# Transformer layer: two attention branches, gated feed-forward, gated embedding, final norm

A Trainium2 kernel in Tile, and a series of changes to it. Each change is traced through the code, then its result is given.

The kernel runs one transformer layer on 256 tokens in two tiles of 128, splitting each float32 operand of its weight products into a rounded `hi` and a remainder `lo` so that three matmuls replace one. Most weight chunks stream through three-slot `raw`, `hi` and `lo` tags: the sync queue loads, the scalar engine rounds, the vector engine subtracts. Projection groups g1 to g4 accumulate in four `acc` banks, while transposes, scores and value products use four `aux` banks. The tensor engine keeps its traced order, and `tick` inserts attention steps between projection pieces; the other engines are mostly scheduled by readiness under tracked dependences. The output projection begins before the attention pools close; its rest, the feed-forward block, embedding gate and final normalisation follow.

## The inputs

The reference program's inputs, by name, type and shape:

~~~text
x: float32 [1, 256, 1024]
p: float32 [1, 1, 256, 256]
g_attn: float32 [1, 1024]
w_in: float32 [1, 1024, 2500]
g_idx_k: float32 [1, 64]
w_out: float32 [1, 1024, 1024]
g_ffn: float32 [1, 1024]
w_gate: float32 [1, 1024, 2816]
w_up: float32 [1, 1024, 2816]
w_down: float32 [1, 2816, 1024]
g_ple: float32 [1, 1024]
w_ple_gate: float32 [1, 1024, 1024]
w_ple_proj: float32 [1, 256, 1024]
g_final: float32 [1024]
~~~

## The kernel

This version passes the check below.

~~~python
from contextlib import ExitStack
import concourse.bass as bass
import concourse.tile as tile
from concourse import mybir
from concourse.masks import make_identity
from concourse._compat import with_exitstack
F32 = mybir.dt.float32
F32R = mybir.dt.float32r
BF16 = mybir.dt.bfloat16
I32 = mybir.dt.int32
AF = mybir.ActivationFunctionType
ALU = mybir.AluOpType
AX = mybir.AxisListType
P = 128
D = 1024
KD = D // P
NT = 2
DFF = 2816
KF = DFF // P
NQ = 512
EPS = 1e-6
BIG = 1e30
NEG = -3.0e38
SENT = -3.3e38
TOPK = 64
LOOK = 3
WARM = 36
NS = 2
W0 = 452
AW = 1 + 256 + W0
URG = 100
IN_GROUPS = [(512, 964), (964, 1476), (1476, 1988), (1988, 2500), (0, 512)]
FF_BLOCKS = [(b * NQ, min(NQ, DFF - b * NQ)) for b in range((DFF + NQ - 1) // NQ)]
def _chunks():
    out = []
    order = [(1, k, 1) for k in range(NS)] + [(1, k, 2) for k in range(NS, KD, 2)]
    order += [(g, k, 4) for g in range(2, 5) for k in (0, 4)]
    out += [(f"g{g}", k, nk, IN_GROUPS[g][1] - IN_GROUPS[g][0], "w_in", IN_GROUPS[g][0]) for g, k, nk in order]
    out.append(("pp", 0, 2, D, "w_ple_proj", 0))
    out += [("wo", k0, 2, D, "w_out", 0) for k0 in (4, 6, 0, 2)]
    for b, (f0, fw) in enumerate(FF_BLOCKS):
        out += [(f"f{b}_{j}", k0, 4, fw, w, f0) for j, w in enumerate(("w_gate", "w_up")) for k0 in (0, 4)]
    out += [("wd", k0, 2, D, "w_down", 0) for k0 in range(0, KF, 2)]
    out += [(f"pg{c}", k0, 4, NQ, "w_ple_gate", c * NQ) for c in range(2) for k0 in (0, 4)]
    return out
CHUNKS = _chunks()
@with_exitstack
def layer_kernel(
    ctx: ExitStack,
    tc: tile.TileContext,
    xa: bass.AP,
    x: bass.AP,
    pT: bass.AP,
    w: bass.AP,
    g_k: bass.AP,
    g_ffn: bass.AP,
    g_ple: bass.AP,
    g_fin: bass.AP,
    cs: bass.AP,
    out: bass.AP,
):
    nc = tc.nc
    ctx.enter_context(tc.manual_schedule(engines={mybir.EngineType.PE}))
    cst = ctx.enter_context(tc.tile_pool(name="cst", bufs=1))
    wp = ctx.enter_context(tc.tile_pool(name="wp", bufs=3))
    act = ctx.enter_context(tc.tile_pool(name="act", bufs=1))
    sm = ctx.enter_context(tc.tile_pool(name="sm", bufs=2))
    ps_acc = ctx.enter_context(tc.tile_pool(name="ps_acc", bufs=4, space=bass.MemoryType.PSUM))
    ps_aux = ctx.enter_context(tc.tile_pool(name="ps_aux", bufs=4, space=bass.MemoryType.PSUM))
    def acc(name):
        return ps_acc.tile([P, NQ], F32, tag="acc", name=name)
    def aux(name):
        return ps_aux.tile([P, NQ], F32, tag="aux", name=name)
    chunks, off = [], 0
    for kind, k0, nk, width, _, _ in CHUNKS:
        n = P * nk * width
        chunks.append((kind, k0, w[off : off + n].rearrange("(p n) -> p n", p=P), nk, width))
        off += n
    index = {(c[0], c[1]): i for i, c in enumerate(chunks)}
    ready = {}
    state = {"hi": 0, "lo": 0}
    tiles = {}
    def load(upto):
        while state["hi"] <= min(upto, len(chunks) - 1):
            i = state["hi"]
            kind, k0, src, nk, cw = chunks[i]
            n = nk * cw
            if nk == 1:
                raw = a2.tile([P, n], F32, tag="pr", name=f"raw{i}", bufs=4)
            else:
                raw = wp.tile([P, 2048], F32, tag="raw", name=f"raw{i}")
            nc.sync.dma_start(raw[:, :n], src)
            if i == len(chunks) - 1:
                hi = state["ff"].tile([P, 2048], F32R, tag="hidH", name=f"hi{i}", bufs=1)
            elif nk == 1:
                hi = a2.tile([P, n], F32R, tag="rt2", name=f"hi{i}")
            else:
                hi = wp.tile([P, 2048], F32R, tag="hi", name=f"hi{i}")
            step = cw * max(1, min(nk, 1024 // cw))
            for o in range(0, n, step):
                nc.scalar.copy(hi[:, o : o + step], raw[:, o : o + step])
            tiles[i] = (raw, hi)
            state["hi"] += 1
    def split(upto):
        load(upto)
        while state["lo"] <= min(upto, len(chunks) - 1):
            i = state["lo"]
            kind, k0, src, nk, cw = chunks[i]
            n = nk * cw
            raw, hi = tiles.pop(i)
            if i == len(chunks) - 1:
                lo = state["ff"].tile([P, 2048], F32R, tag="hidL", name=f"lo{i}", bufs=1)
            elif nk == 1:
                lo = a2.tile([P, n], F32R, tag="r0", name=f"lo{i}")
            else:
                lo = wp.tile([P, 2048], F32R, tag="lo", name=f"lo{i}")
            step = cw * max(1, min(nk, 1024 // cw))
            for o in range(0, n, step):
                e = o + step
                nc.vector.tensor_tensor(
                    lo[:, o:e], raw[:, o:e], hi[:, o:e].bitcast(F32), op=ALU.subtract
                )
            ready[i] = (
                hi[:, :n].rearrange("p (k w) -> p k w", k=nk),
                lo[:, :n].rearrange("p (k w) -> p k w", k=nk),
            )
            state["lo"] += 1
    def need(kind, k0):
        i = index[(kind, k0)]
        load(i + LOOK)
        split(i)
        return ready[i]
    def mm3(ps, aH, aL, wH, wL, start, stop):
        nc.tensor.matmul(ps, aH, wH, start=start, stop=False)
        nc.tensor.matmul(ps, aH, wL, start=False, stop=False)
        nc.tensor.matmul(ps, aL, wH, start=False, stop=stop)
    def urgent():
        return tc.high_priority(offset=URG)
    def tsl(t):
        return slice(t * P, (t + 1) * P)
    def rsqrt(m, n, name):
        y = sm.tile([P, n], F32, tag=f"rs_y{n}", name=f"{name}_y", bufs=6)
        i = sm.tile([P, n], I32, tag=f"rs_i{n}", name=f"{name}_i")
        a = sm.tile([P, n], F32, tag=f"rs_a{n}", name=f"{name}_a")
        h = sm.tile([P, n], F32, tag=f"rs_h{n}", name=f"{name}_h")
        nc.vector.tensor_scalar(i, m.bitcast(I32), 1, None, op0=ALU.arith_shift_right)
        nc.vector.tensor_scalar(y.bitcast(I32), i, -1.0, float(0x5F3759DF), op0=ALU.mult, op1=ALU.add)
        nc.vector.tensor_scalar(h, m, -0.5, None, op0=ALU.mult)
        for _ in range(3):
            if n == 1:
                nc.vector.scalar_tensor_tensor(a, y, h, y, op0=ALU.mult, op1=ALU.mult)
            else:
                nc.vector.tensor_tensor(a, y, y, op=ALU.mult)
                nc.vector.tensor_tensor(a, a, h, op=ALU.mult)
            nc.vector.scalar_tensor_tensor(y, a, 1.5, y, op0=ALU.add, op1=ALU.mult)
        return y
    actx = ExitStack()
    at = actx.enter_context(tc.tile_pool(name="at", bufs=1))
    a2 = actx.enter_context(tc.tile_pool(name="a2", bufs=2))
    wz = wp.tile([P, P], BF16, tag="pTr", name="wz", bufs=1)
    nc.vector.memset(wz, 0.0)
    wps = aux("warm")
    for i in range(WARM):
        nc.tensor.matmul(wps[:, :P], wz, wz, start=i == 0, stop=i == WARM - 1)
    XH = act.tile([P, KD, 256], F32R, tag="XH", name="XH")
    XL = act.tile([P, KD, 256], F32R, tag="XL", name="XL")
    g0 = {}
    pair = {}
    def load_a(k):
        if k < NS:
            raw = a2.tile([P, AW], F32, tag="pT", name=f"a{k}", bufs=2)
            hi = a2.tile([P, W0], F32R, tag="lg", name=f"ahi{k}")
            lo = a2.tile([P, W0], F32R, tag="rel", name=f"alo{k}")
        else:
            if k % 2 == 0:
                pair["raw"] = wp.tile([P, 2048], F32, tag="raw", name=f"a{k}")
                pair["hi"] = wp.tile([P, 2048], F32R, tag="hi", name=f"ahi{k}")
                pair["lo"] = wp.tile([P, 2048], F32R, tag="lo", name=f"alo{k}")
            j = k % 2
            raw = pair["raw"][:, j * AW : (j + 1) * AW]
            hi = pair["hi"][:, j * W0 : (j + 1) * W0]
            lo = pair["lo"][:, j * W0 : (j + 1) * W0]
        nc.sync.dma_start(raw, xa[k * P * AW : (k + 1) * P * AW].rearrange("(p n) -> p n", p=P))
        gain, xk, wk = raw[:, 0:1], raw[:, 1:257], raw[:, 257:AW]
        nc.scalar.activation(XH[:, k, :], xk, AF.Copy, scale=gain)
        if k == 0:
            nc.vector.tensor_copy(hi, wk)
        else:
            nc.scalar.copy(hi, wk)
        nc.vector.scalar_tensor_tensor(
            XL[:, k, :], xk, gain, XH[:, k, :].bitcast(F32), op0=ALU.mult, op1=ALU.subtract
        )
        nc.vector.tensor_tensor(lo, wk, hi.bitcast(F32), op=ALU.subtract)
        g0[k] = (hi, lo)
    for k in range(KD):
        load_a(k)
        if k < NS:
            split(k)
    split(NS + 2)
    h = act.tile([P, NT, D], F32, tag="h", name="h")
    nc.sync.dma_start(h, x)
    cst_cs = cst.tile([P, NT, P], F32, tag="cs", name="cst_cs")
    nc.sync.dma_start(cst_cs, cs)
    gk = cst.tile([P, 64], F32, tag="gk", name="gk")
    nc.sync.dma_start(gk, g_k.partition_broadcast(P))
    mm = sm.tile([P, 2 * NT], F32, tag="mm", name="mm")
    m_x = mm[:, 0:NT]
    ssx = sm.tile([P, NT], F32, tag="ssx", name="ssx")
    for t in range(NT):
        junk = wp.tile([P, D], BF16, tag="pTr", name=f"junk{t}", bufs=1)
        nc.scalar.activation(junk, h[:, t, :], AF.Square, accum_out=ssx[:, t : t + 1])
    load(NS + 3)
    ident = cst.tile([P, P], F32, tag="ident", name="ident")
    make_identity(nc, ident)
    ones = cst.tile([P, 1], F32, tag="ones", name="ones")
    nc.gpsimd.memset(ones, 1.0)
    with actx:
        cadd = at.tile([P, 256], F32, tag="cadd", name="cadd")
        init = at.tile([P, 256], F32, tag="init", name="init")
        for tl, fill in ((cadd, BIG), (init, NEG)):
            nc.gpsimd.memset(tl, 0.0)
            nc.gpsimd.affine_select(
                out=tl[:, P:256], in_=tl[:, P:256], pattern=[[-1, P]], compare_op=ALU.is_ge,
                fill=fill, base=0, channel_multiplier=1,
            )
        kcs = at.tile([P, NT, P], F32, tag="kcs", name="kcs")
        qcs = at.tile([P, NT, P], F32, tag="qcs", name="qcs")
        yH = act.tile([P, KD, 256], F32R, tag="yH", name="yH")
        yL = act.tile([P, KD, 256], F32R, tag="yL", name="yL")
        idxT = at.tile([P, 4, 256], F32, tag="idxT", name="idxT")
        qbT = at.tile([P, 4, 256], F32, tag="qbT", name="qbT")
        kbT = at.tile([P, 4, 256], F32, tag="kbT", name="kbT")
        r0b = at.tile([P, NT, 8, 64], F32, tag="qaT", name="r0b")
        va = at.tile([P, NT, 64], F32, tag="va", name="va")
        vb = at.tile([P, NT, NQ], F32, tag="vb", name="vb")
        w4 = at.tile([P, NT, 4], F32, tag="w4", name="w4")
        dmask = at.tile([P, NT, 256], F32, tag="dmask", name="dmask")
        plan = {}
        def tick(*key):
            for f in plan.pop(key, ()):
                f()
        def piece(g, pss, k, ts):
            if g == 0:
                (wH, wL), r = g0[k], slice(None)
            else:
                c0 = max(c[1] for c in chunks if c[0] == f"g{g}" and c[1] <= k)
                wH, wL = need(f"g{g}", c0)
                wH, wL = wH[:, k - c0, :], wL[:, k - c0, :]
            width = wH.shape[1]
            for n, (aT, wT) in enumerate(((XH, wH), (XL, wH), (XH, wL)) if len(ts) > 1 else ((XH, wH), (XH, wL), (XL, wH))):
                for t in ts:
                    nc.tensor.matmul(
                        pss[t][:, :width], aT[:, k, tsl(t)], wT,
                        start=k == 0 and n == 0, stop=k == KD - 1 and n == 2,
                    )
        def group(g, pss, first=0):
            for i in range(first, KD):
                for k in (i - i % 2, i - i % 2 + 1):
                    piece(g, pss, k, (i % 2,))
                tick(f"g{g}", i)
        def rope(dst, src, tab, nh, name):
            t2 = a2.tile([P, 8, 64], F32, tag="rt2", name=f"{name}_t2")
            nc.vector.tensor_tensor(dst, src, tab[:, 0:64].unsqueeze(1).to_broadcast([P, nh, 64]), op=ALU.mult)
            nc.vector.tensor_tensor(
                t2[:, :nh, 0:32], src[:, :, 32:64], tab[:, 64:96].unsqueeze(1).to_broadcast([P, nh, 32]), op=ALU.mult
            )
            nc.vector.tensor_tensor(
                t2[:, :nh, 32:64], src[:, :, 0:32], tab[:, 96:128].unsqueeze(1).to_broadcast([P, nh, 32]), op=ALU.mult
            )
            nc.vector.tensor_tensor(dst, dst, t2[:, :nh, :], op=ALU.add)
        r0s = {}
        rxk = {}
        def evac_g0(pss):
            mv = sm.tile([P, NT, 2], F32, tag="mv", name="mv", bufs=1)
            for t in range(NT):
                st = sm.tile([P, 6], F32, tag="st", name=f"st{t}")
                nc.vector.bn_stats(st, pss[t][:, 384:448])
                nc.vector.bn_aggr(mv[:, t, :], st)
            nc.vector.tensor_scalar(m_x, ssx, 1.0 / D, EPS, op0=ALU.mult, op1=ALU.add)
            nc.vector.scalar_tensor_tensor(mm[:, NT : 2 * NT], m_x, EPS, mv[:, :, 1], op0=ALU.mult, op1=ALU.add)
            rr = rsqrt(mm, 2 * NT, "rx")
            rx, sk = rr[:, 0:NT], rr[:, NT : 2 * NT]
            rq = sm.tile([P, NT], F32, tag="rq", name="rq", bufs=1)
            nc.vector.tensor_scalar(rq, rx, -0.125, None, op0=ALU.mult)
            rxk["rx"] = rx
            for t in range(NT):
                nc.scalar.activation(kcs[:, t, :], cst_cs[:, t, :], AF.Copy, scale=rx[:, t : t + 1])
            for t in range(NT):
                nc.scalar.activation(qcs[:, t, :], cst_cs[:, t, :], AF.Copy, scale=rq[:, t : t + 1])
                nc.scalar.activation(va[:, t, :], pss[t][:, 64:128], AF.Copy, scale=rx[:, t : t + 1])
                nc.vector.tensor_scalar(
                    w4[:, t, :], pss[t][:, 448:452], rx[:, t : t + 1], 0.0625, op0=ALU.mult, op1=ALU.mult
                )
            for t in range(NT):
                r0 = r0b[:, t, :, :]
                kn = sm.tile([P, 64], F32, tag="kn", name=f"kn{t}")
                nc.vector.tensor_scalar(
                    kn, pss[t][:, 384:448], mv[:, t, 0:1], sk[:, t : t + 1], op0=ALU.subtract, op1=ALU.mult
                )
                nc.vector.tensor_tensor(kn, kn, gk, op=ALU.mult)
                rope(r0[:, 6:8, :], kn.unsqueeze(1).to_broadcast([P, 2, 64]), cst_cs[:, t, :], 2, f"ki{t}")
                rope(r0[:, 0:6, :], pss[t][:, 0:384].rearrange("p (h d) -> p h d", d=64), kcs[:, t, :], 6, f"r0{t}")
                nc.vector.tensor_copy(r0[:, 1, :], r0[:, 0, :])
                r0s[t] = r0
        def transpose4(src, dstT, t, name):
            pt = aux(name)
            for b in range(4):
                nc.tensor.transpose(pt[:, b * P : (b + 1) * P], src[:, b * P : (b + 1) * P], ident)
            with urgent():
                nc.scalar.copy(dstT[:, :, tsl(t)], pt.rearrange("p (b n) -> p b n", b=4))
        def tp_idx(t):
            transpose4(r0s[t].rearrange("p h d -> p (h d)"), idxT, t, f"tidx{t}")
        ropes = {}
        def evac_rope(g, pss, tabs, name):
            for t in range(NT):
                r = a2.tile([P, 8, 64], F32, tag="r0", name=f"{name}{t}")
                rope(r, pss[t].rearrange("p (h d) -> p h d", d=64), tabs[:, t, :], 8, f"{name}{t}")
                ropes[(g, t)] = r
        def tp_rope(g, t, dstT):
            transpose4(ropes[(g, t)].rearrange("p h d -> p (h d)"), dstT, t, f"tr{g}{t}")
        scores = {}
        def qk_idx(t):
            n = (t + 1) * P
            s = scores[t] = a2.tile([P, 256], F32, tag="score", name=f"score{t}")
            off = 256 - n
            rels = []
            for e in range(2):
                ps = aux(f"qki{t}_{e}")
                r = slice(64 * e, 64 * e + 64)
                for i in range(2):
                    nc.tensor.matmul(
                        ps[:, i * n : (i + 1) * n], idxT[r, 1 + i, tsl(t)], idxT[r, 3, 0:n], start=True, stop=True
                    )
                rel = a2.tile([P, NQ], F32, tag="rel", name=f"rel{t}_{e}")
                nc.scalar.activation(rel[:, : 2 * n], ps[:, : 2 * n], AF.Relu)
                rels.append(rel)
            for hd in range(4):
                i = hd // 2
                prev = init[:, off:256] if hd == 0 else s[:, :n]
                nc.vector.scalar_tensor_tensor(
                    s[:, :n], rels[hd % 2][:, i * n : (i + 1) * n], w4[:, t, hd : hd + 1], prev, op0=ALU.mult, op1=ALU.add
                )
        def topk(t):
            n = (t + 1) * P
            off = 256 - n
            s = scores[t]
            m8 = sm.tile([P, 8], F32, tag="m8", name=f"m8_{t}")
            for _ in range(TOPK // 8):
                nc.vector.max(m8, s[:, :n])
                nc.vector.match_replace(s[:, :n], m8, s[:, :n], SENT)
            nc.vector.tensor_scalar(dmask[:, t, :n], s[:, :n], -3.2e38, BIG, op0=ALU.is_gt, op1=ALU.mult)
            nc.vector.tensor_tensor(dmask[:, t, :n], dmask[:, t, :n], cadd[:, off:256], op=ALU.max)
        class Unit:
            def __init__(self, kind, t, h0):
                self.kind, self.t, self.h0 = kind, t, h0
                self.n = (t + 1) * P
                self.nb = NQ // self.n
                self.name = f"{kind}{t}{h0}"
            def qk(self):
                t, n, nb = self.t, self.n, self.nb
                nh = 2 * nb
                pss = [aux(f"qk_{self.name}{e}") for e in range(2)]
                for i in range(nb):
                    for e in range(2):
                        r = slice(64 * e, 64 * e + 64)
                        pair = self.h0 // 2 + i
                        if self.kind == "a":
                            q, k = qaT[r, pair, tsl(t)], idxT[r, 0, 0:n]
                        else:
                            q, k = qbT[r, pair, tsl(t)], kbT[r, pair, 0:n]
                        nc.tensor.matmul(pss[e][:, i * n : (i + 1) * n], q, k, start=True, stop=True)
                mask = dmask[:, t, :n] if self.kind == "a" else cadd[:, 256 - n : 256]
                self.pr = []
                mn = sm.tile([P, 8], F32, tag="mn", name=f"mn_{self.name}", bufs=3)
                su = sm.tile([P, 8], F32, tag="su", name=f"su_{self.name}", bufs=3)
                rc = sm.tile([P, 8], F32, tag="rc", name=f"rc_{self.name}", bufs=3)
                for e in range(2):
                    ps = pss[e]
                    lg = a2.tile([P, NQ], F32, tag="lg", name=f"lg_{self.name}{e}")
                    pr = a2.tile([P, NQ], F32, tag="pr", name=f"pr_{self.name}{e}", bufs=4)
                    for i in range(nb):
                        sl = slice(i * n, (i + 1) * n)
                        j = e * nb + i
                        nc.vector.tensor_tensor_reduce(
                            lg[:, sl], ps[:, sl], mask, 1.0, 3.0e38, ALU.add, ALU.min, mn[:, j : j + 1]
                        )
                    for i in range(nb):
                        sl = slice(i * n, (i + 1) * n)
                        j = e * nb + i
                        nc.scalar.activation(
                            pr[:, sl], lg[:, sl], AF.Exp, bias=mn[:, j : j + 1], scale=-1.0, accum_out=su[:, j : j + 1]
                        )
                    je = slice(e * nb, (e + 1) * nb)
                    nc.vector.reciprocal(rc[:, je], su[:, je])
                    p3 = pr.rearrange("p (i n) -> p i n", i=nb)
                    nc.vector.tensor_tensor(p3, p3, rc[:, je].unsqueeze(2).to_broadcast([P, nb, n]), op=ALU.mult)
                    self.pr.append(pr)
                self.pT = a2.tile([P, 2, NQ], F32, tag="pT", name=f"pT_{self.name}", bufs=2)
            def tp(self, e):
                pt = aux(f"pt_{self.name}{e}")
                for b in range(4):
                    nc.tensor.transpose(pt[:, b * P : (b + 1) * P], self.pr[e][:, b * P : (b + 1) * P], ident)
                with urgent():
                    nc.scalar.copy(self.pT[:, e, :], pt)
            def pv(self):
                t, nb = self.t, self.nb
                ns = t + 1
                pv = aux(f"pv_{self.name}")
                for i in range(nb):
                    for s in range(ns):
                        for e in range(2):
                            hd = self.h0 + 2 * i + e
                            v = va[:, s, :] if self.kind == "a" else vb[:, s, hd * 64 : (hd + 1) * 64]
                            b = i * ns + s
                            nc.tensor.matmul(
                                pv[64 * e : 64 * e + 64, i * P : (i + 1) * P],
                                v, self.pT[:, e, b * P : (b + 1) * P], start=s == 0, stop=s == ns - 1,
                            )
                k0 = (0 if self.kind == "a" else 4) + self.h0 // 2
                src = pv[:, : nb * P].rearrange("p (k n) -> p k n", k=nb)
                with urgent():
                    nc.scalar.copy(yH[:, k0 : k0 + nb, tsl(t)], src)
                    nc.vector.tensor_tensor(
                        yL[:, k0 : k0 + nb, tsl(t)], src, yH[:, k0 : k0 + nb, tsl(t)].bitcast(F32), op=ALU.subtract
                    )
        B = [Unit("b", t, h0) for t, h0 in ((0, 0), (1, 0), (1, 4))]
        A = [Unit("a", t, h0) for t, h0 in ((0, 0), (1, 0), (1, 4))]
        def at_tick(key, *fs):
            plan.setdefault(key, []).extend(fs)
        def tp(u, e):
            return lambda: u.tp(e)
        at_tick(("g3", 0), lambda: tp_idx(0))
        at_tick(("g3", 1), lambda: tp_idx(1))
        at_tick(("g3", 2), lambda: tp_rope(1, 0, qbT))
        at_tick(("g3", 3), lambda: tp_rope(1, 1, qbT))
        at_tick(("g3", 4), lambda: qk_idx(0))
        at_tick(("g3", 5), lambda: qk_idx(1))
        at_tick(("g3", 7), lambda: tp_rope(2, 0, kbT))
        at_tick(("g4", 0), lambda: tp_rope(2, 1, kbT))
        at_tick(("g4", 1), B[0].qk)
        at_tick(("g4", 3), B[1].qk)
        at_tick(("g4", 5), tp(B[0], 0))
        at_tick(("g4", 6), tp(B[0], 1))
        at_tick(("g4", 6), B[2].qk)
        at_tick(("g4", 7), B[0].pv, lambda: topk(0))
        at_tick(("pp", 0), tp(B[1], 0))
        at_tick(("pp", 0), lambda: topk(1))
        at_tick(("pp", 1), tp(B[1], 1))
        at_tick(("pp", 2), B[1].pv, tp(B[2], 0))
        at_tick(("pp", 3), tp(B[2], 1), lambda: tp_rope(4, 0, qaT))
        at_tick(("wb", 0), B[2].pv, lambda: tp_rope(4, 1, qaT))
        at_tick(("wb", 0), A[0].qk)
        at_tick(("wb", 2), A[1].qk)
        at_tick(("wb", 3), tp(A[0], 0))
        at_tick(("wb", 4), tp(A[0], 1))
        at_tick(("wb", 5), A[0].pv, A[2].qk)
        at_tick(("wb", 6), tp(A[1], 0))
        at_tick(("wb", 7), tp(A[1], 1))
        at_tick(("wa", 0), A[1].pv, tp(A[2], 0))
        at_tick(("wa", 1), tp(A[2], 1))
        at_tick(("wa", 2), A[2].pv)
        p0 = [aux(f"g0_{t}") for t in range(NT)]
        p1 = [acc(f"g1_{t}") for t in range(NT)]
        for k in range(KD):
            piece(0, p0, k, range(NT))
            if k < NS:
                piece(1, p1, k, range(NT))
        split(NS + 3)
        evac_g0(p0)
        split(NS + 4)
        group(1, p1, NS)
        rx = rxk["rx"]
        evac_rope(1, p1, qcs, "qb")
        p2 = [acc(f"g2_{t}") for t in range(NT)]
        group(2, p2)
        evac_rope(2, p2, kcs, "kb")
        p3 = [acc(f"g3_{t}") for t in range(NT)]
        group(3, p3)
        for t in range(NT):
            nc.scalar.activation(vb[:, t, :], p3[t], AF.Copy, scale=rx[:, t : t + 1])
        p4 = [acc(f"g4_{t}") for t in range(NT)]
        qaT = at.tile([P, 4, 256], F32, tag="qaT", name="qaT")
        group(4, p4)
        evac_rope(4, p4, qcs, "qa")
        pp = act.tile([P, NT, D], F32, tag="pp", name="pp")
        pTr = wp.tile([P, 512], F32, tag="pTr", name="pTr", bufs=1)
        pTH = wp.tile([P, 2, 256], F32R, tag="pTH", name="pTH", bufs=1)
        pTL = wp.tile([P, 2, 256], F32R, tag="pTL", name="pTL", bufs=1)
        nc.sync.dma_start(pTr, pT)
        nc.scalar.copy(pTH.rearrange("p k n -> p (k n)"), pTr)
        nc.vector.tensor_tensor(
            pTL.rearrange("p k n -> p (k n)"), pTr, pTH.rearrange("p k n -> p (k n)").bitcast(F32), op=ALU.subtract
        )
        for t in range(NT):
            for c in range(2):
                ps = acc(f"pp{t}{c}")
                wH, wL = need("pp", 0)
                cc = slice(c * NQ, (c + 1) * NQ)
                for k in range(2):
                    mm3(ps, pTH[:, k, tsl(t)], pTL[:, k, tsl(t)], wH[:, k, cc], wL[:, k, cc], k == 0, k == 1)
                nc.scalar.copy(pp[:, t, cc], ps)
                tick("pp", 2 * t + c)
        po = {(t, c): acc(f"wo{t}{c}") for t in range(NT) for c in range(2)}
        def wo_mms(kk, t, c):
            wH, wL = need("wo", kk - kk % 2)
            cc = slice(c * NQ, (c + 1) * NQ)
            mm3(po[(t, c)], yH[:, kk, tsl(t)], yL[:, kk, tsl(t)], wH[:, kk % 2, cc], wL[:, kk % 2, cc], kk == 4, kk == 3)
        for kk in (4, 5, 6, 7):
            for t in range(NT):
                for c in range(2):
                    wo_mms(kk, t, c)
                tick("wb", 2 * (kk - 4) + t)
        i = 0
        for c in range(2):
            for kk in range(4):
                wo_mms(kk, 0, c)
                if kk % 2:
                    tick("wa", i)
                    i += 1
    gB = {}
    for nm, g in (("ffn", g_ffn), ("ple", g_ple), ("fin", g_fin)):
        gB[nm] = act.tile([P, D], F32, tag="gB", name=f"gB{nm}", bufs=2)
        nc.sync.dma_start(gB[nm], g.partition_broadcast(P))
    ff = state["ff"] = ctx.enter_context(tc.tile_pool(name="ff", bufs=2))
    hgs = {}
    def pre(t, c, g, ps):
        cc = slice(c * NQ, (c + 1) * NQ)
        with urgent():
            nc.vector.tensor_tensor(h[:, t, cc], h[:, t, cc], ps, op=ALU.add)
        hg = act.tile([P, NQ], F32, tag="hg", name=f"hg_{g}{t}{c}", bufs=3)
        with urgent():
            nc.vector.tensor_tensor(hg, h[:, t, cc], gB[g][:, cc], op=ALU.mult)
        hgs[(t, c)] = hg
    def trn(t, c, XHn, XLn, name):
        hg = hgs[(t, c)]
        pt = aux(f"ht_{name}{t}{c}")
        for b in range(4):
            nc.tensor.transpose(pt[:, b * P : (b + 1) * P], hg[:, b * P : (b + 1) * P], ident)
        pv = pt.rearrange("p (b n) -> p b n", b=4)
        kk = slice(4 * c, 4 * c + 4)
        with urgent():
            nc.scalar.copy(XHn[:, kk, tsl(t)], pv)
            nc.vector.tensor_tensor(XLn[:, kk, tsl(t)], pv, XHn[:, kk, tsl(t)].bitcast(F32), op=ALU.subtract)
    FH = act.tile([P, KD, 256], F32R, tag="XH", name="FH")
    FL = act.tile([P, KD, 256], F32R, tag="XL", name="FL")
    for c in range(2):
        pre(0, c, "ffn", po[(0, c)])
    for kk in range(4):
        wo_mms(kk, 1, 0)
    trn(0, 0, FH, FL, "f")
    pre(1, 0, "ffn", po[(1, 0)])
    for kk in range(4):
        wo_mms(kk, 1, 1)
        if kk == 1:
            trn(0, 1, FH, FL, "f")
    pre(1, 1, "ffn", po[(1, 1)])
    def rstd_h(t, name):
        s1 = sm.tile([P, 1], F32, tag="ss1", name=f"ss_{name}{t}")
        m1 = sm.tile([P, 1], F32, tag="m1", name=f"m_{name}{t}")
        sqt = ff.tile([P, D], BF16, tag="sqt", name=f"sq_{name}{t}", bufs=1)
        nc.scalar.activation(sqt, h[:, t, :], AF.Square, accum_out=s1)
        nc.vector.tensor_scalar(m1, s1, 1.0 / D, EPS, op0=ALU.mult, op1=ALU.add)
        return rsqrt(m1, 1, f"{name}{t}")
    hidH = ff.tile([P, KF, 256], F32R, tag="hidH", name="hidH", bufs=1)
    hidL = ff.tile([P, KF, 256], F32R, tag="hidL", name="hidL", bufs=1)
    rf = {0: rstd_h(0, "f")}
    def hid_T(b, t, hid, w):
        nb = w // P
        pt = aux(f"hidt{b}{t}")
        for i in range(nb):
            nc.tensor.transpose(pt[:, i * P : (i + 1) * P], hid[:, i * P : (i + 1) * P], ident)
        pv = pt[:, :w].rearrange("p (b n) -> p b n", b=nb)
        kk = slice(4 * b, 4 * b + nb)
        nc.scalar.copy(hidH[:, kk, tsl(t)], pv)
        nc.vector.tensor_tensor(hidL[:, kk, tsl(t)], pv, hidH[:, kk, tsl(t)].bitcast(F32), op=ALU.subtract)
    pend = []
    for b, (f0, w) in enumerate(FF_BLOCKS):
        pgu = {}
        for j in range(2):
            for t in range(NT):
                ps = acc(f"ff{b}{t}{j}")
                for k in range(KD):
                    wH, wL = need(f"f{b}_{j}", k - k % 4)
                    mm3(
                        ps[:, :w], FH[:, k, tsl(t)], FL[:, k, tsl(t)], wH[:, k % 4, :], wL[:, k % 4, :],
                        k == 0, k == KD - 1,
                    )
                    if (b, j, t) == (0, 0, 0) and k in (4, 7):
                        trn(1, int(k == 7), FH, FL, "f")
                pgu[(j, t)] = ps
                if b == 0 and (j, t) == (0, 0):
                    rf[1] = rstd_h(1, "f")
                if pend:
                    hid_T(*pend.pop(0))
                if j == 0:
                    sg = ff.tile([P, NQ], F32, tag="sg", name=f"sg{b}{t}", bufs=3)
                    nc.scalar.activation(sg[:, :w], ps[:, :w], AF.Silu, scale=rf[t])
                    pgu[("s", t)] = sg
                else:
                    hid = ff.tile([P, NQ], F32, tag="hid", name=f"hid{b}{t}", bufs=3)
                    nc.vector.scalar_tensor_tensor(
                        hid[:, :w], ps[:, :w], rf[t], pgu[("s", t)][:, :w], op0=ALU.mult, op1=ALU.mult
                    )
                    pend.append((b, t, hid, w))
    pd = {(t, c): acc(f"wd{t}{c}") for t in range(NT) for c in range(2)}
    TAILK = KF - 4
    def wd_mms(k, t, c):
        wH, wL = need("wd", k - k % 2)
        cc = slice(c * NQ, (c + 1) * NQ)
        mm3(pd[(t, c)], hidH[:, k, tsl(t)], hidL[:, k, tsl(t)], wH[:, k % 2, cc], wL[:, k % 2, cc], k == 0, k == KF - 1)
    for k in range(TAILK):
        for t in range(NT):
            for c in range(2):
                wd_mms(k, t, c)
        if k == 4:
            hid_T(*pend.pop(0))
    UH = act.tile([P, KD, 256], F32R, tag="XH", name="UH")
    UL = act.tile([P, KD, 256], F32R, tag="XL", name="UL")
    for t in range(NT):
        for c in range(2):
            for k in range(TAILK, KF):
                wd_mms(k, t, c)
                if (t, c, k) == (1, 1, TAILK + 1):
                    trn(0, 1, UH, UL, "u")
            pre(t, c, "ple", pd[(t, c)])
            if (t, c) == (1, 0):
                trn(0, 0, UH, UL, "u")
    ru = {0: rstd_h(0, "u")}
    def ple_mms(t, c, ps, o, w, hook=None):
        for k in range(KD):
            wH, wL = need(f"pg{c}", k - k % 4)
            mm3(
                ps[:, :w], UH[:, k, tsl(t)], UL[:, k, tsl(t)], wH[:, k % 4, o : o + w], wL[:, k % 4, o : o + w],
                k == 0, k == KD - 1,
            )
            if hook:
                hook(k)
    def ple_evac(t, f0, w, ps, prev):
        cc = slice(f0, f0 + w)
        sg = ff.tile([P, NQ], F32, tag="sg", name=f"sgp{t}{f0}", bufs=3)
        nc.scalar.activation(sg[:, :w], ps[:, :w], AF.Sigmoid, scale=ru[t])
        nc.vector.tensor_tensor(sg[:, :w], sg[:, :w], pp[:, t, cc], op=ALU.mult)
        nc.vector.tensor_tensor(h[:, t, cc], h[:, t, cc], sg[:, :w], op=ALU.add)
        sqt = ff.tile([P, NQ], F32, tag="hid", name=f"sq_o{t}{f0}", bufs=3)
        s3 = sm.tile([P, 1], F32, tag="s3", name=f"s3{t}{f0}")
        if prev is None:
            nc.scalar.activation(sqt[:, :w], h[:, t, cc], AF.Square, accum_out=s3)
        else:
            nc.vector.tensor_tensor_reduce(
                sqt[:, :w], h[:, t, cc], h[:, t, cc], 1.0, prev, ALU.mult, ALU.add, s3
            )
        if not (t == 1 and f0 >= NQ):
            nc.gpsimd.tensor_tensor(h[:, t, cc], h[:, t, cc], gB["fin"][:, cc], op=ALU.mult)
        return s3
    def hook(k):
        if k in (4, 7):
            trn(1, int(k == 7), UH, UL, "u")
    eps = cst.tile([P, 1], F32, tag="eps", name="eps")
    nc.gpsimd.memset(eps, EPS)
    ps = acc("pg00")
    ple_mms(0, 0, ps, 0, NQ, hook)
    ru[1] = rstd_h(1, "u")
    sp = ple_evac(0, 0, NQ, ps, None)
    ps = acc("pg01")
    ple_mms(0, 1, ps, 0, NQ)
    sp = ple_evac(0, NQ, NQ, ps, sp)
    s0 = sp
    ps = acc("pg10")
    ple_mms(1, 0, ps, 0, NQ)
    with tc.manual_schedule(engines={mybir.EngineType.PE, mybir.EngineType.Activation, mybir.EngineType.DVE}):
        sp = ple_evac(1, 0, NQ, ps, None)
        m = sm.tile([P, 1], F32, tag="m3", name="m30")
        nc.vector.tensor_scalar(m, s0, 1.0 / D, EPS, op0=ALU.mult, op1=ALU.add)
        r = rsqrt(m, 1, "o0")
        for j in range(2):
            ps = acc(f"pg11{j}")
            ple_mms(1, 1, ps, j * 256, 256)
            sp = ple_evac(1, NQ + j * 256, 256, ps, sp)
            if j == 0:
                for a in (0, NQ):
                    nc.scalar.activation(h[:, 0, a : a + NQ], h[:, 0, a : a + NQ], AF.Copy, scale=r)
                    nc.sync.dma_start(out[tsl(0), a : a + NQ], h[:, 0, a : a + NQ])
        rt = sm.tile([P, 1], F32, tag="m3", name="rt")
        nc.scalar.activation(rt, sp, AF.Sqrt, bias=eps, scale=1.0 / D)
        r = sm.tile([P, 1], F32, tag="m3r", name="r1")
        nc.vector.reciprocal(r, rt)
        nc.vector.scalar_tensor_tensor(h[:, 1, NQ:], h[:, 1, NQ:], r, gB["fin"][:, NQ:], op0=ALU.mult, op1=ALU.mult)
        nc.sync.dma_start(out[tsl(1), NQ:], h[:, 1, NQ:])
        nc.scalar.activation(h[:, 1, :NQ], h[:, 1, :NQ], AF.Copy, scale=r)
        nc.scalar.dma_start(out[tsl(1), :NQ], h[:, 1, :NQ])
_INS = ["xa", "x", "pT", "w", "g_k", "g_ffn", "g_ple", "g_fin", "cs"]
_OUTS = [((256, D), "float32")]
def _tables():
    import numpy as np
    inv = (np.float64(10000.0) ** (-np.arange(32) / 32)).astype(np.float32)
    ang = (np.arange(256, dtype=np.float32)[:, None] * inv[None, :]).astype(np.float64)
    c, s = np.cos(ang).astype(np.float32), np.sin(ang).astype(np.float32)
    tab = np.concatenate([c, c, -s, s], axis=1)
    return np.ascontiguousarray(tab.reshape(2, P, P).transpose(1, 0, 2))
def _pack(inputs):
    import numpy as np
    a = {k: np.asarray(v) for k, v in inputs.items()}
    def rows(w):
        return np.ascontiguousarray(w.reshape(-1, P, w.shape[-1]).transpose(1, 0, 2))
    xT = a["x"][0].T.reshape(KD, P, 256)
    gT = a["g_attn"][0].reshape(KD, P, 1)
    w0 = a["w_in"][0][:, IN_GROUPS[0][0] : IN_GROUPS[0][1]].reshape(KD, P, W0)
    flat = [
        rows(a[name][0][k0 * P : (k0 + nk) * P, c0 : c0 + width]).ravel() for _, k0, nk, width, name, c0 in CHUNKS
    ]
    return {
        "xa": np.ascontiguousarray(np.concatenate([gT, xT, w0], axis=2)).ravel(),
        "x": rows(a["x"][0]),
        "pT": rows(np.ascontiguousarray(a["p"][0, 0].T)).reshape(P, -1),
        "w": np.concatenate(flat),
        "g_k": a["g_idx_k"][0],
        "g_ffn": a["g_ffn"][0],
        "g_ple": a["g_ple"][0],
        "g_fin": a["g_final"],
        "cs": _tables(),
    }
def kernel(**inputs):
    import numpy as _np
    import concourse.bacc as _bacc
    import concourse.tile as _tile
    from concourse import mybir as _mybir
    from concourse.bass_utils import run_bass_kernel_spmd as _run
    packed = _pack(inputs)
    nc = _bacc.Bacc("TRN2", target_bir_lowering=False, num_devices=1)
    arrays, args = {}, []
    for name in _INS:
        a = _np.ascontiguousarray(packed[name])
        arrays[f"in_{name}_dram"] = a
        args.append(nc.dram_tensor(f"in_{name}_dram", a.shape, _mybir.dt.from_np(a.dtype), kind="ExternalInput").ap())
    for i, (shape, dtype) in enumerate(_OUTS):
        dt = _mybir.dt.from_np(_np.dtype(dtype))
        args.append(nc.dram_tensor(f"out_{i}_dram", shape, dt, kind="ExternalOutput").ap())
    with _tile.TileContext(nc) as tc:
        layer_kernel(tc, *args)
    r = _run(nc, [arrays], core_ids=[0])
    return r.results[0]["out_0_dram"].reshape(1, 256, D)
~~~

## The check

Each version is built for the chip and then run in the instruction-level simulator with its race detector on. The run must end, and the outputs must be finite and agree with the reference within bounds. A version can fail by a data race (a PSUM bank conflict among them), a semaphore race, a deadlock, NaN or inf, wrong values, a read of memory that it has not written, or a refusal by the build. The simulator fills memory that was never written with NaN and refuses most reads of bytes that still belong to an earlier tile. Tile gives a tile its slot at its first write; tiles of one tag take their slots in the order in which the code first writes them, while other ready work may be reordered; a deadlock over slots is found when the kernel is built.

## Change 1, to the kernel above

~~~diff
--- before.py
+++ after.py
@@ -442,7 +442,7 @@
         at_tick(("g4", 5), tp(B[0], 0))
         at_tick(("g4", 6), tp(B[0], 1))
         at_tick(("g4", 6), B[2].qk)
-        at_tick(("g4", 7), B[0].pv, lambda: topk(0))
+        at_tick(("g4", 7), lambda: topk(0), B[0].pv)
         at_tick(("pp", 0), tp(B[1], 0))
         at_tick(("pp", 0), lambda: topk(1))
         at_tick(("pp", 1), tp(B[1], 1))
~~~

The change swaps two entries queued on the last g4 tick, so that topk(0) is traced before B[0].pv. Two things are to be checked: whether topk(0) reads and writes only scores, m8 and dmask data that does not depend on B[0].pv, and whether B[0].pv still gets its aux slot and its complete pT and vb when its matmuls come up in the PE order.

`topk(0)` reads `scores[0]` and `cadd`, cycles through `m8` and ends in `dmask[:, 0, :n]` with n = 128. `scores[0]` is finished by `qk_idx(0)` at tick ("g3", 4), and the first reader of that `dmask` part after it is `A[0].qk` at ("wb", 0). `B[0].pv` reads `pT` and `vb` and writes an aux tile, `yH` and `yL`. The two entries share no tile. `topk` issues only vector instructions, so the traced order on the tensor engine is the same either way.

`B[0]` has nb = 4 and one key tile, so `pv` issues 8 matmuls into one aux tile. `tp(B[0], 0)` at ("g4", 5) and `tp(B[0], 1)` at ("g4", 6) fill both `pT` halves, and `vb` is written from `p3` before `group(4, p4)`. The four aux tiles ahead are two transposes of `B[0]` and two score tiles of `B[2].qk`. The oldest is freed by its scalar copy into `pT[:, 0, :]`, which waits on neither swapped entry. Slot and operands arrive, and the values stay the same.

Verdict: it passes the check.

Result: the version passed the check.

## Change 2, to the kernel above

~~~diff
--- before.py
+++ after.py
@@ -197,6 +197,7 @@
         if k < NS:
             split(k)
     split(NS + 2)
+    load(NS + 3)
     h = act.tile([P, NT, D], F32, tag="h", name="h")
     nc.sync.dma_start(h, x)
     cst_cs = cst.tile([P, NT, P], F32, tag="cs", name="cst_cs")
@@ -209,7 +210,7 @@
     for t in range(NT):
         junk = wp.tile([P, D], BF16, tag="pTr", name=f"junk{t}", bufs=1)
         nc.scalar.activation(junk, h[:, t, :], AF.Square, accum_out=ssx[:, t : t + 1])
-    load(NS + 3)
+    load(NS + 5)
     ident = cst.tile([P, P], F32, tag="ident", name="ident")
     make_identity(nc, ident)
     ones = cst.tile([P, 1], F32, tag="ones", name="ones")
@@ -247,7 +248,7 @@
                 wH, wL = need(f"g{g}", c0)
                 wH, wL = wH[:, k - c0, :], wL[:, k - c0, :]
             width = wH.shape[1]
-            for n, (aT, wT) in enumerate(((XH, wH), (XL, wH), (XH, wL)) if len(ts) > 1 else ((XH, wH), (XH, wL), (XL, wH))):
+            for n, (aT, wT) in enumerate(((XH, wH), (XL, wH), (XH, wL)) if len(ts) > 1 and k else ((XH, wH), (XH, wL), (XL, wH))):
                 for t in ts:
                     nc.tensor.matmul(
                         pss[t][:, :width], aT[:, k, tsl(t)], wT,
~~~

The change calls load(NS + 3) earlier, extends the later load to NS + 5, and reorders the three products of two-tile pieces at k equal to 0. Two things are to be checked: whether the raw and hi slots for the added chunks are released by work that does not wait on those loads, and whether each pss accumulation keeps its three products with start first and stop last.

The `raw`, `hi` and `lo` tags have three slots each. After the three `load_a` pairs, chunks 2, 3, 4 take them, then 5, 6, 7. `raw5`, `raw6` and `raw7` follow the copies and subtractions of chunks 2, 3, 4, which `split(NS + 2)` traces earlier and which wait only for their loads, the `load_a` pairs and g0 matmuls. `hi5`, `hi6` and `hi7` follow the g1 matmuls on k = 2, 3, then 4, 5, then 6, 7. Those read chunks 2 to 4, `XH` and `XL`, and add into `p1`, which holds two of four acc slots. None of them reads `h` or a chunk above 4, so no wait points back.

At k = 0 a two-tile piece now runs `(XH, wH)`, `(XH, wL)`, `(XL, wH)`: the same three products. `start` still falls on k = 0, n = 0, and `stop` on k = 7, n = 2. Each `pss[t]` is 512 float32 wide, one bank. The Trainium skill's page "PSUM — Partial Sum Buffer" confines a group's opening clear to its own bank, so the start for t = 1 leaves `pss[0]` alone.

Verdict: it passes the check.

Result: the version passed the check.

## Change 3, on top of change 1

~~~diff
--- before.py
+++ after.py
@@ -230,7 +230,7 @@
         idxT = at.tile([P, 4, 256], F32, tag="idxT", name="idxT")
         qbT = at.tile([P, 4, 256], F32, tag="qbT", name="qbT")
         kbT = at.tile([P, 4, 256], F32, tag="kbT", name="kbT")
-        r0b = at.tile([P, NT, 8, 64], F32, tag="qaT", name="r0b")
+        qaT = at.tile([P, 4, 256], F32, tag="qaT", name="qaT")
         va = at.tile([P, NT, 64], F32, tag="va", name="va")
         vb = at.tile([P, NT, NQ], F32, tag="vb", name="vb")
         w4 = at.tile([P, NT, 4], F32, tag="w4", name="w4")
@@ -292,7 +292,7 @@
                     w4[:, t, :], pss[t][:, 448:452], rx[:, t : t + 1], 0.0625, op0=ALU.mult, op1=ALU.mult
                 )
             for t in range(NT):
-                r0 = r0b[:, t, :, :]
+                r0 = a2.tile([P, 8, 64], F32, tag="r0", name=f"r0_{t}")
                 kn = sm.tile([P, 64], F32, tag="kn", name=f"kn{t}")
                 nc.vector.tensor_scalar(
                     kn, pss[t][:, 384:448], mv[:, t, 0:1], sk[:, t : t + 1], op0=ALU.subtract, op1=ALU.mult
@@ -479,7 +479,6 @@
         for t in range(NT):
             nc.scalar.activation(vb[:, t, :], p3[t], AF.Copy, scale=rx[:, t : t + 1])
         p4 = [acc(f"g4_{t}") for t in range(NT)]
-        qaT = at.tile([P, 4, 256], F32, tag="qaT", name="qaT")
         group(4, p4)
         evac_rope(4, p4, qcs, "qa")
         pp = act.tile([P, NT, D], F32, tag="pp", name="pp")
~~~

The change drops r0b, gives each r0 a tile from the a2 tag r0, and creates qaT at the head of the block. Two things are to be checked: whether tp_idx can release the r0 slots without waiting on matmuls that need evac_rope to free p1, and whether qaT holds only the rotated g4 queries from its first write to its last read.

Tag `r0` of `a2` has two slots. `r0_0` and `r0_1` take both in `evac_g0`, and their last readers are the transposes of `tp_idx(0)` and `tp_idx(1)` at ticks ("g3", 0) and ("g3", 1). The next tile of the tag is the first `qb` tile of `evac_rope(1, p1, qcs, "qb")`, whose rope frees `p1[0]`.

The tensor engine keeps traced order. `p1` and `p2` fill all four acc slots. `group(3, p3)` issues pieces k = 0 and 1 into `p3[0]` before tick ("g3", 0), so that first matmul needs a fifth acc slot. `p1[0]` is held until its rope runs; the rope waits for an `r0` slot; the slot waits for `tp_idx(0)`; `tp_idx(0)` stands behind the matmul. `p2` cannot help, since its `kb` tiles follow `qb` in the same tag. The circle is closed.

`qaT` is now its tag's only tile, filled by `tp_rope(4, 0, qaT)` and `tp_rope(4, 1, qaT)` and read by the A units, so that place is sound. The build ends in a deadlock over slots.

Verdict: it deadlocks.

Result: the version deadlocked.

~~~text
DeadlockException: Deadlock detected!
Tile qb0_434 (needed by I-436, InstTensorTensor from kernel.py::263) is waiting for a slot of tag 'r0' of pool 'a2' (bufs=2); all of that tag's slots are held by r0_0_355, r0_1_370.
Tile g3_0_518 (needed by I-528, InstMatmult from kernel.py::252) is waiting for a slot of tag 'acc' of pool 'ps_acc' (bufs=4); all of that tag's slots are held by g1_0_255, g1_1_256, g2_0_446, g2_1_447.
Tile hi10_522 (needed by I-523, InstTensorCopy from kernel.py::101) is waiting for a slot of tag 'hi' of pool 'wp' (bufs=3); all of that tag's slots are held by hi7_419, hi8_450, hi9_479.
Tile raw13_750 (needed by I-751, InstDMACopy from kernel.py::92) is waiting for a slot of tag 'raw' of pool 'wp' (bufs=3); all of that tag's slots are held by raw10_520, raw11_576, raw12_648.
[cut]
~~~

## Change 4, on top of change 1

~~~diff
--- before.py
+++ after.py
@@ -292,7 +292,7 @@
                     w4[:, t, :], pss[t][:, 448:452], rx[:, t : t + 1], 0.0625, op0=ALU.mult, op1=ALU.mult
                 )
             for t in range(NT):
-                r0 = r0b[:, t, :, :]
+                r0 = a2.tile([P, 8, 64], F32, tag="ri", name=f"r0_{t}")
                 kn = sm.tile([P, 64], F32, tag="kn", name=f"kn{t}")
                 nc.vector.tensor_scalar(
                     kn, pss[t][:, 384:448], mv[:, t, 0:1], sk[:, t : t + 1], op0=ALU.subtract, op1=ALU.mult
~~~

The change takes each r0 from a new two-buffer a2 tag, ri, and leaves the r0b tile declared but unused. Two things are to be checked: whether the tag qaT still serves qaT correctly with r0b never written, and whether all pools open together, with ri added to a2, fit in the SBUF bytes usable per partition.

A tile gets its slot at its first write, and `r0b` now has none. `qaT` is the only tile written under its tag: `tp_rope(4, 0, qaT)` and `tp_rope(4, 1, qaT)` fill it and the A units read it. The tag keeps one slot of 4,096 B, so this place holds.

Bytes per partition, tiles padded to 32 B: `wp` has 9 × 8,192 + 3 × 2,048 = 79,872. `act` has six tiles of 8,192, `gB` 8,192 and `hg` 6,144, together 63,488. `at` sums to 27,168, `cst` to 1,856 and `sm` to 2,208. These five pools take 174,592.

`a2` held `pr` and `pT` at 8,192 each, `rt2`, `r0`, `lg` and `rel` at 4,096 each and `score` at 2,048: 34,816. `ri` adds 2 × 2,048, making 38,912. The Trainium skill's page "SBUF — State Buffer" gives 224 KiB less a 16 KiB descriptor scratch, 212,992 B. All six pools are open together and need 213,504, so `a2` finds no room and the build refuses it.

Verdict: the build refuses it.

Result: the version was refused by the build.

~~~text
ValueError: Not enough space for pool "a2" with 38 kb per partition, max_allocated=0 in MemoryType.SB. There was 37.34375 kb per partition left
  Pool allocated at kernel.py:159
  line 739, in kernel: layer_kernel(tc, *args)
~~~

## Change 5, to the kernel above

~~~diff
--- before.py
+++ after.py
@@ -196,20 +196,22 @@
         load_a(k)
         if k < NS:
             split(k)
-    split(NS + 2)
+    split(NS)
     h = act.tile([P, NT, D], F32, tag="h", name="h")
     nc.sync.dma_start(h, x)
-    cst_cs = cst.tile([P, NT, P], F32, tag="cs", name="cst_cs")
-    nc.sync.dma_start(cst_cs, cs)
-    gk = cst.tile([P, 64], F32, tag="gk", name="gk")
-    nc.sync.dma_start(gk, g_k.partition_broadcast(P))
+    split(NS + 1)
     mm = sm.tile([P, 2 * NT], F32, tag="mm", name="mm")
     m_x = mm[:, 0:NT]
     ssx = sm.tile([P, NT], F32, tag="ssx", name="ssx")
     for t in range(NT):
         junk = wp.tile([P, D], BF16, tag="pTr", name=f"junk{t}", bufs=1)
         nc.scalar.activation(junk, h[:, t, :], AF.Square, accum_out=ssx[:, t : t + 1])
+    split(NS + 2)
     load(NS + 3)
+    cst_cs = cst.tile([P, NT, P], F32, tag="cs", name="cst_cs")
+    nc.sync.dma_start(cst_cs, cs)
+    gk = cst.tile([P, 64], F32, tag="gk", name="gk")
+    nc.sync.dma_start(gk, g_k.partition_broadcast(P))
     ident = cst.tile([P, P], F32, tag="ident", name="ident")
     make_identity(nc, ident)
     ones = cst.tile([P, 1], F32, tag="ones", name="ones")
~~~

The change interleaves the early split calls with the h load and its Square passes, and moves the cst_cs and gk loads behind load(NS + 3). Two things are to be checked: whether raw, hi and lo slots still rotate without a cycle in the new order, and whether cst_cs and gk can land for evac_g0 without waiting on work that needs them.

Each of `raw`, `hi` and `lo` has three slots and still meets its tiles in the order of three `load_a` pairs, then chunks 2, 3, 4, 5. For chunks 2 to 4, `raw` is free after the pair's own copies and subtractions, and `hi` and `lo` after the g0 matmuls on k = 2 to 7, which read only `xa` data. `raw5` follows chunk 2's copy and subtraction. `hi5` follows the g1 matmuls on k = 2, 3, whose inputs are chunk 2, `XH` and `XL`. The Square passes use `h`, `ssx` and tag `pTr`, which `wz` leaves after 36 warm matmuls. No wait points back.

`cst_cs` and `gk` each own a tag in `cst`, so neither load waits for a slot. Traced before them on the sync queue is the load of `raw5`, which waits for chunk 2's subtraction and through it for g0 matmuls at k = 2 and 3. None of these reads `cst_cs`, `gk` or an output of `evac_g0`. `evac_g0` is the first reader of both, and the tracked read-after-write dependence holds it until they land.

Verdict: it passes the check.

Result: the version passed the check.

## Change 6, on top of change 5

~~~diff
--- before.py
+++ after.py
@@ -25,6 +25,7 @@
 TOPK = 64
 LOOK = 3
 WARM = 36
+PF = {"g2": 0.375, "g3": 0.375, "g4": 0.25}
 NS = 2
 W0 = 452
 AW = 1 + 256 + W0
@@ -115,8 +116,13 @@
             else:
                 lo = wp.tile([P, 2048], F32R, tag="lo", name=f"lo{i}")
             step = cw * max(1, min(nk, 1024 // cw))
-            for o in range(0, n, step):
-                e = o + step
+            np_ = int(PF.get(kind, 0) * n) // P * P
+            if np_:
+                nc.gpsimd.tensor_tensor(
+                    lo[:, n - np_ : n], raw[:, n - np_ : n], hi[:, n - np_ : n].bitcast(F32), op=ALU.subtract
+                )
+            cuts = list(range(0, n - np_, step)) + [n - np_]
+            for o, e in zip(cuts, cuts[1:]):
                 nc.vector.tensor_tensor(
                     lo[:, o:e], raw[:, o:e], hi[:, o:e].bitcast(F32), op=ALU.subtract
                 )
@@ -232,7 +238,7 @@
         idxT = at.tile([P, 4, 256], F32, tag="idxT", name="idxT")
         qbT = at.tile([P, 4, 256], F32, tag="qbT", name="qbT")
         kbT = at.tile([P, 4, 256], F32, tag="kbT", name="kbT")
-        r0b = at.tile([P, NT, 8, 64], F32, tag="qaT", name="r0b")
+        qaT = at.tile([P, 4, 256], F32, tag="qaT", name="qaT")
         va = at.tile([P, NT, 64], F32, tag="va", name="va")
         vb = at.tile([P, NT, NQ], F32, tag="vb", name="vb")
         w4 = at.tile([P, NT, 4], F32, tag="w4", name="w4")
@@ -272,30 +278,31 @@
             nc.vector.tensor_tensor(dst, dst, t2[:, :nh, :], op=ALU.add)
         r0s = {}
         rxk = {}
+        def rx_stats():
+            nc.vector.tensor_scalar(m_x, ssx, 1.0 / D, EPS, op0=ALU.mult, op1=ALU.add)
+            rx = rxk["rx"] = rsqrt(m_x, NT, "rx")
+            for t in range(NT):
+                nc.gpsimd.tensor_scalar(kcs[:, t, :], cst_cs[:, t, :], rx[:, t : t + 1], None, op0=ALU.mult)
+                nc.gpsimd.tensor_scalar(
+                    qcs[:, t, :], cst_cs[:, t, :], rx[:, t : t + 1], -0.125, op0=ALU.mult, op1=ALU.mult
+                )
         def evac_g0(pss):
             mv = sm.tile([P, NT, 2], F32, tag="mv", name="mv", bufs=1)
             for t in range(NT):
                 st = sm.tile([P, 6], F32, tag="st", name=f"st{t}")
                 nc.vector.bn_stats(st, pss[t][:, 384:448])
                 nc.vector.bn_aggr(mv[:, t, :], st)
-            nc.vector.tensor_scalar(m_x, ssx, 1.0 / D, EPS, op0=ALU.mult, op1=ALU.add)
             nc.vector.scalar_tensor_tensor(mm[:, NT : 2 * NT], m_x, EPS, mv[:, :, 1], op0=ALU.mult, op1=ALU.add)
-            rr = rsqrt(mm, 2 * NT, "rx")
-            rx, sk = rr[:, 0:NT], rr[:, NT : 2 * NT]
-            rq = sm.tile([P, NT], F32, tag="rq", name="rq", bufs=1)
-            nc.vector.tensor_scalar(rq, rx, -0.125, None, op0=ALU.mult)
-            rxk["rx"] = rx
+            rx, sk = rxk["rx"], rsqrt(mm[:, NT : 2 * NT], NT, "sk")
             for t in range(NT):
-                nc.scalar.activation(kcs[:, t, :], cst_cs[:, t, :], AF.Copy, scale=rx[:, t : t + 1])
-            for t in range(NT):
-                nc.scalar.activation(qcs[:, t, :], cst_cs[:, t, :], AF.Copy, scale=rq[:, t : t + 1])
                 nc.scalar.activation(va[:, t, :], pss[t][:, 64:128], AF.Copy, scale=rx[:, t : t + 1])
                 nc.vector.tensor_scalar(
                     w4[:, t, :], pss[t][:, 448:452], rx[:, t : t + 1], 0.0625, op0=ALU.mult, op1=ALU.mult
                 )
             for t in range(NT):
-                r0 = r0b[:, t, :, :]
+                r0 = a2.tile([P, 8, 64], F32, tag="r0", name=f"r0_{t}")
                 kn = sm.tile([P, 64], F32, tag="kn", name=f"kn{t}")
+                kr = sm.tile([P, 64], F32, tag="kr", name=f"kr{t}")
                 nc.vector.tensor_scalar(
                     kn, pss[t][:, 384:448], mv[:, t, 0:1], sk[:, t : t + 1], op0=ALU.subtract, op1=ALU.mult
                 )
@@ -431,26 +438,29 @@
             plan.setdefault(key, []).extend(fs)
         def tp(u, e):
             return lambda: u.tp(e)
-        at_tick(("g3", 0), lambda: tp_idx(0))
-        at_tick(("g3", 1), lambda: tp_idx(1))
-        at_tick(("g3", 2), lambda: tp_rope(1, 0, qbT))
-        at_tick(("g3", 3), lambda: tp_rope(1, 1, qbT))
-        at_tick(("g3", 4), lambda: qk_idx(0))
-        at_tick(("g3", 5), lambda: qk_idx(1))
-        at_tick(("g3", 7), lambda: tp_rope(2, 0, kbT))
-        at_tick(("g4", 0), lambda: tp_rope(2, 1, kbT))
-        at_tick(("g4", 1), B[0].qk)
-        at_tick(("g4", 3), B[1].qk)
-        at_tick(("g4", 5), tp(B[0], 0))
-        at_tick(("g4", 6), tp(B[0], 1))
-        at_tick(("g4", 6), B[2].qk)
-        at_tick(("g4", 7), B[0].pv, lambda: topk(0))
-        at_tick(("pp", 0), tp(B[1], 0))
-        at_tick(("pp", 0), lambda: topk(1))
-        at_tick(("pp", 1), tp(B[1], 1))
-        at_tick(("pp", 2), B[1].pv, tp(B[2], 0))
-        at_tick(("pp", 3), tp(B[2], 1), lambda: tp_rope(4, 0, qaT))
-        at_tick(("wb", 0), B[2].pv, lambda: tp_rope(4, 1, qaT))
+        at_tick(("g2", 3), lambda: tp_idx(0))
+        at_tick(("g2", 4), lambda: tp_idx(1))
+        at_tick(("g2", 5), lambda: qk_idx(0))
+        at_tick(("g2", 6), lambda: qk_idx(1))
+        at_tick(("g2", 7), lambda: tp_rope(1, 0, qbT))
+        at_tick(("g3", 0), lambda: tp_rope(1, 1, qbT))
+        at_tick(("g3", 3), lambda: tp_rope(2, 0, kbT))
+        at_tick(("g3", 4), lambda: tp_rope(2, 1, kbT))
+        at_tick(("g3", 5), B[0].qk)
+        at_tick(("g3", 7), B[1].qk)
+        at_tick(("g4", 0), tp(B[0], 0))
+        at_tick(("g4", 1), tp(B[0], 1))
+        at_tick(("g4", 3), B[0].pv)
+        at_tick(("g4", 3), B[2].qk)
+        at_tick(("g4", 4), lambda: topk(0))
+        at_tick(("g4", 7), lambda: topk(1))
+        at_tick(("g4", 4), tp(B[1], 0))
+        at_tick(("g4", 5), tp(B[1], 1))
+        at_tick(("g4", 7), B[1].pv)
+        at_tick(("pp", 0), tp(B[2], 0))
+        at_tick(("pp", 1), tp(B[2], 1))
+        at_tick(("pp", 2), lambda: tp_rope(4, 0, qaT))
+        at_tick(("pp", 3), B[2].pv, lambda: tp_rope(4, 1, qaT))
         at_tick(("wb", 0), A[0].qk)
         at_tick(("wb", 2), A[1].qk)
         at_tick(("wb", 3), tp(A[0], 0))
@@ -467,9 +477,10 @@
             piece(0, p0, k, range(NT))
             if k < NS:
                 piece(1, p1, k, range(NT))
-        split(NS + 3)
+        rx_stats()
+        split(NS + 4)
+        split(NS + 5)
         evac_g0(p0)
-        split(NS + 4)
         group(1, p1, NS)
         rx = rxk["rx"]
         evac_rope(1, p1, qcs, "qb")
@@ -481,7 +492,6 @@
         for t in range(NT):
             nc.scalar.activation(vb[:, t, :], p3[t], AF.Copy, scale=rx[:, t : t + 1])
         p4 = [acc(f"g4_{t}") for t in range(NT)]
-        qaT = at.tile([P, 4, 256], F32, tag="qaT", name="qaT")
         group(4, p4)
         evac_rope(4, p4, qcs, "qa")
         pp = act.tile([P, NT, D], F32, tag="pp", name="pp")
~~~

The change gives GpSimd part of the lo subtraction, computes rx, kcs and qcs in rx_stats, moves r0 to an a2 tag, and brings attention ticks forward. Two things are to be checked: whether the GpSimd range and cuts in split together cover every lo column exactly once, and whether the r0, pT, pr and acc slots are released in an order the new ticks allow.

For g2 and g3, n = 2,048 and `np_` = 768: GpSimd writes 1,280 to 2,048 and `cuts` is [0, 1024, 1280]. For g4, `np_` = 512: GpSimd writes from 1,536 and `cuts` is [0, 1024, 1536]. Other kinds have `np_` = 0 and `cuts` ending in n. Every column is written once. All operands lie in SBUF, and the Trainium skill's page "GPSIMD Engine Reference" bars GpSimd from PSUM, not from SBUF.

`r0_0` and `r0_1` hold both `r0` slots until `tp_idx` at ("g2", 3) and ("g2", 4). Ahead of the first stand only warm-up and g0 to g2 matmuls, and `p1` and `p2` fit the four acc slots. Then `qb` is written and frees `p1` for `p3`; `tp_rope(1, ...)` at ("g2", 7) and ("g3", 0) makes room for `kb`, which frees `p2` for `p4`.

`B[0]` and `B[1]` fill the four `pr` slots; `tp(B[0], 1)` at ("g4", 1) precedes `B[2].qk` at ("g4", 3). `pT` has two slots, and `B[0].pv` at ("g4", 3) precedes `B[2]`'s first transpose at ("pp", 0). Each release stands ahead of its need.

Verdict: it passes the check.

Result: the version passed the check.

## Change 7, on top of change 6

~~~diff
--- before.py
+++ after.py
@@ -116,13 +116,8 @@
             else:
                 lo = wp.tile([P, 2048], F32R, tag="lo", name=f"lo{i}")
             step = cw * max(1, min(nk, 1024 // cw))
-            np_ = int(PF.get(kind, 0) * n) // P * P
-            if np_:
-                nc.gpsimd.tensor_tensor(
-                    lo[:, n - np_ : n], raw[:, n - np_ : n], hi[:, n - np_ : n].bitcast(F32), op=ALU.subtract
-                )
-            cuts = list(range(0, n - np_, step)) + [n - np_]
-            for o, e in zip(cuts, cuts[1:]):
+            for o in range(0, n, step):
+                e = o + step
                 nc.vector.tensor_tensor(
                     lo[:, o:e], raw[:, o:e], hi[:, o:e].bitcast(F32), op=ALU.subtract
                 )
@@ -307,7 +302,8 @@
                     kn, pss[t][:, 384:448], mv[:, t, 0:1], sk[:, t : t + 1], op0=ALU.subtract, op1=ALU.mult
                 )
                 nc.vector.tensor_tensor(kn, kn, gk, op=ALU.mult)
-                rope(r0[:, 6:8, :], kn.unsqueeze(1).to_broadcast([P, 2, 64]), cst_cs[:, t, :], 2, f"ki{t}")
+                rope(kr.unsqueeze(1), kn.unsqueeze(1), cst_cs[:, t, :], 1, f"ki{t}")
+                nc.vector.tensor_copy(r0[:, 6:8, :], kr.unsqueeze(1).to_broadcast([P, 2, 64]))
                 rope(r0[:, 0:6, :], pss[t][:, 0:384].rearrange("p (h d) -> p h d", d=64), kcs[:, t, :], 6, f"r0{t}")
                 nc.vector.tensor_copy(r0[:, 1, :], r0[:, 0, :])
                 r0s[t] = r0
@@ -401,8 +397,10 @@
                         )
                     je = slice(e * nb, (e + 1) * nb)
                     nc.vector.reciprocal(rc[:, je], su[:, je])
-                    p3 = pr.rearrange("p (i n) -> p i n", i=nb)
-                    nc.vector.tensor_tensor(p3, p3, rc[:, je].unsqueeze(2).to_broadcast([P, nb, n]), op=ALU.mult)
+                    for i in range(nb):
+                        sl = slice(i * n, (i + 1) * n)
+                        j = e * nb + i
+                        nc.vector.tensor_scalar(pr[:, sl], pr[:, sl], rc[:, j : j + 1], None, op0=ALU.mult)
                     self.pr.append(pr)
                 self.pT = a2.tile([P, 2, NQ], F32, tag="pT", name=f"pT_{self.name}", bufs=2)
             def tp(self, e):
~~~

The change returns the whole lo subtraction to the vector engine, rotates the index key once into kr before copying it to two heads, and scales pr slice by slice. Two things are to be checked: whether r0[:, 6:8, :] receives the complete rotated key from kr in both heads, and whether each pr slice is multiplied by the rc column of its own row sums.

`rope` on `kr.unsqueeze(1)` runs with nh = 1. Its first instruction writes all 64 columns of `kr`; the next two fill `t2` columns 0:32 from `kn` 32:64 and 32:64 from `kn` 0:32; the fourth adds all 64 columns of `t2` into `kr`. The `tensor_copy` reads `kr`, so the tracked dependence holds it behind that add. Its source is `kr` broadcast to [P, 2, 64], so heads 6 and 7 both get the rotated key. Later writes touch `r0[:, 0:6, :]` and `r0[:, 1, :]` only.

`su[:, j : j + 1]` collects the Exp sum of `pr[:, sl]`, where j = e * nb + i and sl spans i * n to (i + 1) * n. `reciprocal` fills `rc[:, je]`, columns e * nb to (e + 1) * nb. The new `tensor_scalar` pairs the same sl and j: columns 0–3 and 4–7 at nb = 4, 0–1 and 2–3 at nb = 2. The nb slices cover all 512 columns.

In `split` the step divides n for every chunk, so the vector loop again covers `lo` whole.

Verdict: it passes the check.

Result: the version passed the check.

## Change 8, on top of change 6

~~~diff
--- before.py
+++ after.py
@@ -307,7 +307,8 @@
                     kn, pss[t][:, 384:448], mv[:, t, 0:1], sk[:, t : t + 1], op0=ALU.subtract, op1=ALU.mult
                 )
                 nc.vector.tensor_tensor(kn, kn, gk, op=ALU.mult)
-                rope(r0[:, 6:8, :], kn.unsqueeze(1).to_broadcast([P, 2, 64]), cst_cs[:, t, :], 2, f"ki{t}")
+                rope(kr.unsqueeze(1), kn.unsqueeze(1), cst_cs[:, t, :], 1, f"ki{t}")
+                nc.vector.tensor_copy(r0[:, 6:8, :], kr.unsqueeze(1).to_broadcast([P, 2, 64]))
                 rope(r0[:, 0:6, :], pss[t][:, 0:384].rearrange("p (h d) -> p h d", d=64), kcs[:, t, :], 6, f"r0{t}")
                 nc.vector.tensor_copy(r0[:, 1, :], r0[:, 0, :])
                 r0s[t] = r0
@@ -401,8 +402,10 @@
                         )
                     je = slice(e * nb, (e + 1) * nb)
                     nc.vector.reciprocal(rc[:, je], su[:, je])
-                    p3 = pr.rearrange("p (i n) -> p i n", i=nb)
-                    nc.vector.tensor_tensor(p3, p3, rc[:, je].unsqueeze(2).to_broadcast([P, nb, n]), op=ALU.mult)
+                    for i in range(nb):
+                        sl = slice(i * n, (i + 1) * n)
+                        j = e * nb + i
+                        nc.vector.tensor_scalar(pr[:, sl], pr[:, sl], rc[:, j : j + 1], None, op0=ALU.mult)
                     self.pr.append(pr)
                 self.pT = a2.tile([P, 2, NQ], F32, tag="pT", name=f"pT_{self.name}", bufs=2)
             def tp(self, e):
~~~

The change rotates the index key once into kr, copies it into two heads of r0, and replaces the broadcast multiply on pr with one tensor_scalar per slice. Two things are to be checked: whether rope with one head fills all of kr before the copy into r0[:, 6:8, :], and whether column j of rc matches slice i of pr for both values of e.

In `rope` with nh = 1, `dst` is `kr` seen as [P, 1, 64] and `src` is `kn` in the same shape. The cosine product writes columns 0:64. The sine products write `t2[:, :1, 0:32]` and `t2[:, :1, 32:64]`, and the last instruction adds both halves, so no column of `kr` or of that `t2` slice is left unwritten. `tensor_copy` reads `kr` afterwards, ordered by the tracked dependence, and its broadcast source puts the 64 values in head 6 and in head 7.

One `su` and one `rc` of 8 columns serve both e of a unit, while each e has its own `pr`. The Exp on `pr[:, sl]` sums into column j = e * nb + i, and `reciprocal` covers e * nb to (e + 1) * nb before the multiplies that read it. At nb = 4, n = 128, e = 0 uses columns 0–3 and e = 1 uses 4–7; at nb = 2, n = 256, they use 0–1 and 2–3. The multiply takes the Exp's own sl and j, so each slice is scaled by its own row sums, and `tp` reads `pr` after it.

Verdict: it passes the check.

Result: the version passed the check.
